# A change to a kernel

A Trainium2 kernel in raw Bass. Each change is traced through the code before it is run; then its result is given, and at the end why.

## The inputs

From the reference program:

~~~python
D_MODEL = 2048
BATCH = 1
SEQ = 256
DEPTH = 1
HEAD_DIM = 128
N_HEAD_SLOTS = 8
DILATED_GROUPS = ((128, 1), (512, 4), (2048, 16))
N_GROUPS = len(DILATED_GROUPS)
ATTN_WIDTH = N_HEAD_SLOTS * HEAD_DIM
POOL_WINDOWS = (2, 4, 8, 16)
N_POOL_GROUPS = len(POOL_WINDOWS)
POOL_WIDTH = D_MODEL // 2
POOL_GROUP = POOL_WIDTH // N_POOL_GROUPS
N_BRANCHES = 2
SPLIT_SIZES = (N_GROUPS * ATTN_WIDTH,
               N_GROUPS * ATTN_WIDTH,
               N_GROUPS * ATTN_WIDTH,
               ATTN_WIDTH,
               POOL_WIDTH,
               POOL_WIDTH,
               N_BRANCHES * D_MODEL)
IN_WIDTH = sum(SPLIT_SIZES)
DEEPNORM_ALPHA = (2.0 * DEPTH) ** 0.25
DEEPNORM_BETA = (8.0 * DEPTH) ** -0.25
LN_EPS = 1e-5
NEG_INF = -1e30
kernel_name = "hybrid_dilated_attn_pool_gated_deepnorm"
_drawn_inputs = setup_inputs
def setup_inputs(seed: int = 0) -> dict:
    key = jax.random.key(seed)
    ks = jax.random.split(key, 11)
    f32 = jnp.float32
    x = jax.random.normal(ks[0], (BATCH, SEQ, D_MODEL), f32)
    w_in = jax.random.normal(ks[1], (DEPTH, D_MODEL, IN_WIDTH), f32) * D_MODEL ** -0.5
    b_gate = jax.random.normal(ks[2], (DEPTH, N_BRANCHES * D_MODEL), f32) * 0.02
    w_pool = jax.random.normal(ks[3], (DEPTH, N_POOL_GROUPS, POOL_GROUP, POOL_GROUP), f32) * POOL_GROUP ** -0.5
    pool_scale = 1.0 + 0.02 * jax.random.normal(ks[4], (DEPTH, POOL_WIDTH), f32)
    w_proj_attn = jax.random.normal(ks[5], (DEPTH, ATTN_WIDTH, D_MODEL), f32) * ATTN_WIDTH ** -0.5 * DEEPNORM_BETA
    w_proj_pool = jax.random.normal(ks[6], (DEPTH, POOL_WIDTH, D_MODEL), f32) * POOL_WIDTH ** -0.5 * DEEPNORM_BETA
    w_out = jax.random.normal(ks[7], (DEPTH, D_MODEL, D_MODEL), f32) * D_MODEL ** -0.5 * DEEPNORM_BETA
    ln_gamma = 1.0 + 0.02 * jax.random.normal(ks[8], (DEPTH, D_MODEL), f32)
    ln_beta = 0.02 * jax.random.normal(ks[9], (DEPTH, D_MODEL), f32)
    return {"x": x, "w_in": w_in, "b_gate": b_gate, "w_pool": w_pool, "pool_scale": pool_scale,
            "w_proj_attn": w_proj_attn, "w_proj_pool": w_proj_pool, "w_out": w_out,
            "ln_gamma": ln_gamma, "ln_beta": ln_beta}
def setup_inputs(seed=0):
    import zlib
    import numpy as np
    out = dict(_drawn_inputs(seed))
    spreads = {}
    factors = {'b_gate': 8.0,
     'pool_scale': 8.0,
     'w_proj_attn': 3.109,
     'ln_gamma': 2.862,
     'ln_beta': 2.783}
    for name, (base, spread) in spreads.items():
        noise = np.random.default_rng([zlib.crc32(name.encode()), seed]).standard_normal(out[name].shape)
        drawn = base * np.exp(spread * noise) if base else spread * noise
        out[name] = __import__('jax').numpy.asarray(drawn.astype(out[name].dtype))
    for name, factor in factors.items():
        out[name] = (out[name] * factor).astype(out[name].dtype)
    return out
~~~

## The kernel

This version passes the check below. Parts that the changes do not touch are left out, as marked.

~~~python
from contextlib import ExitStack
import numpy as np
import concourse.bass as bass
from concourse import mybir
F32 = mybir.dt.float32
F32R = mybir.dt.float32r
ALU = mybir.AluOpType
ACT = mybir.ActivationFunctionType
P = 128
SEQ = 256
D_MODEL = 2048
HEADS = 8
HEAD_DIM = 128
DILATED = ((128, 1), (512, 4), (2048, 16))
GROUPS = len(DILATED)
POOL_WINDOWS = (2, 4, 8, 16)
POOL_GROUP = 256
POOL_WIDTH = D_MODEL // 2
POOL_TILES = POOL_WIDTH // P
POOL_STEPS = 4
POOL_COEFS = POOL_STEPS + 1
LN_EPS = 1e-5
ALPHA = 2.0 ** 0.25
SCALE = HEAD_DIM ** -0.5
NEG_INF = -1e30
TT = SEQ // P
KT = D_MODEL // P
OT = D_MODEL // P
HALF = KT // 2
CHUNK = KT * P
RING = 3
AHEAD = 2
WARM_UP = 8
KEEP_UP = 10
PIECES = tuple((k, k + 2) for k in range(0, KT, 2))
ABREAST = RING
SIDE_BY_SIDE = 5
BY_CHUNK = 3
APART = (ABREAST - 1, ABREAST)
PIECE_COLS = SEQ + ABREAST * P
A_STEPS, A_CHUNKS = HEADS, 12
B_STEPS, B_CHUNKS = 4, 12
A_BANKED = A_CHUNKS - GROUPS
POOL_MAP = A_STEPS * A_CHUNKS
B_FIRST = POOL_MAP + 1
C_FIRST = B_FIRST + B_STEPS * B_CHUNKS
CHUNKS = C_FIRST + OT
BLOCK = 512
ROWS = 5
BLOCKS = D_MODEL // BLOCK
BLOCK_CHUNKS = OT // BLOCKS
BLOCK_KT = KT // BLOCK_CHUNKS
FROM = 1
V_FIRST, Z_ATTN, U_POOL, Z_POOL = 6, 9, 10, 11
SCORES_AFTER, SOFTMAX_SUM, PT_AFTER, PT_SPLIT = 6, 7, 8, 9
assert V_FIRST % RING == 0 and GROUPS == RING
KEYS = SEQ + (GROUPS - 1) * P
PT_BANKS = 2
PAD = 16
LINE = 512
FIRST_TOGETHER, A_TOGETHER, B_TOGETHER = 2, 1, 1
assert all(dilation % TT == 0 for _, dilation in DILATED[1:])
TOKENS = np.arange(SEQ).reshape(P, TT).T.reshape(-1)
def banked(n, j):
    if n == 0:
        return j - min(max(j - V_FIRST, 0), GROUPS)
    return A_STEPS * A_BANKED + n - B_FIRST + j
def banked_per(n):
    return A_BANKED if n == 0 else B_CHUNKS
def layer_kernel(nc, first_d, x_d, stream_d, bias_d, scale_d, gamma_d, rows_d, row_kind_d, ident_d, mask_d,
                 coef_d, inv_d, beta_d, out_d):
    with ExitStack() as ctx:
        def sem(name):
            return ctx.enter_context(nc.semaphore(name))
        def psum(name, shape):
            return ctx.enter_context(nc.psum_tensor(name, shape, F32))
        arena = ctx.enter_context(nc.sbuf_tensor("arena", [P, 206 * 256], F32))
# ... lines 78 to 80 left out
        def place(at, items):
            made = []
            for name, shape, dt in items:
                made.append(nc.alloc_sbuf_tensor_at(name, [P] + shape, dt, offset=at))
                at += 4 * int(np.prod(shape))
            return at, made
# ... lines 87 to 105 left out
        at, (szp, corr, gate_f, th_gate, gate, mixed_f, sum_f) = place(at_szp, [
            ("szp", [POOL_TILES, SEQ], F32), ("corr", [2, SEQ], F32), ("gate_f", [2, SEQ], F32),
            ("th_gate", [2, SEQ], F32), ("gate", [2, SEQ], F32), ("mixed_f", [SEQ], F32),
            ("sum_f", [SEQ], F32)])
        at_phase = at
        end_a, (q_hi, q_lo, keys, v_hi, v_lo, mask, s_sb, pt, mixed_corr, silu_za,
                qk_f, u_pad, pool_a, pool_b, inv) = place(at_phase, [
                    ("q_hi", [GROUPS, SEQ], F32R), ("q_lo", [GROUPS, SEQ], F32R),
                    ("keys", [GROUPS, 2, SEQ], F32R),
                    ("v_hi", [TT, GROUPS * P], F32R),
                    ("v_lo", [TT, GROUPS * P], F32R), ("mask", [TT, KEYS], F32),
# ... lines 117 to 137 left out
        proj_ps = psum("proj_ps", [P, 2, 512])
        attn_ps = psum("attn_ps", [P, 4 * 512])
        value_ps = psum("value_ps", [P, 512])
        mixed_ps = psum("mixed_ps", [P, 512])
        v_ps = (attn_ps[:, 1536:1536 + GROUPS * P], value_ps[:, 0:GROUPS * P])
        proj_pair = attn_ps[:, 0:1024].rearrange("p (b c) -> p b c", b=2)
        def block_sum(c, t):
            return (value_ps, mixed_ps)[t] if c % 2 == 0 else attn_ps[:, (2 + t) * 512:(3 + t) * 512]
        HALF_BLOCK = BLOCK // 2
# ... lines 147 to 160 left out
        lo_split = sem("lo_split")
        chunk_done = sem("chunk_done")
        act_evac = sem("act_evac")
        tanh_done = sem("tanh_done")
        proj_free = sem("proj_free")
# ... lines 166 to 171 left out
        v_hi_done = sem("v_hi_done")
        v_split = sem("v_split")
        pt_ready = sem("pt_ready")
        pt_hi_done = sem("pt_hi_done")
        pt_split = sem("pt_split")
# ... lines 177 to 181 left out
        pool_ready = sem("pool_ready")
        yp_f_ready = sem("yp_f_ready")
        yp_hi_done = sem("yp_hi_done")
        yp_split = sem("yp_split")
# ... lines 186 to 199 left out
        N_CONSTS = 6
        CONSTS = 16 * N_CONSTS
# ... lines 202 to 223 left out
        def apart(j):
            return attn_ps[:, (j - APART[0]) * 512:(j - APART[0] + 1) * 512]
# ... lines 226 to 255 left out
        def _(pe):
            mm, turn = nc.tensor.matmul, nc.tensor.transpose
            ring_hi = w_hi[:, :, :].rearrange("p r c -> p (r c)")
            ring_lo = w_lo[:, :, :].rearrange("p r c -> p (r c)")
            def product(out, a_hi, a_lo, b_hi, b_lo, first=True, last=True):
                mm(out, a_hi, b_hi, start=first, stop=False)
                mm(out, a_hi, b_lo, start=False, stop=False)
                return mm(out, a_lo, b_hi, start=False, stop=last)
# ... lines 264 to 273 left out
            def chunk(n, j, i, per, moving, together=A_TOGETHER):
                slot = (n + j) % RING
                for half in range(2):
                    pe.wait_ge(lo_split, 2 * (n + j) + half + 1 + i * (2 * per))
                    for k in range(half * HALF, (half + 1) * HALF, together):
                        done = k_tiles(slot, range(k, k + together), moving)
                done.then_inc(chunk_done, 1)
            def next_bank(n, j, i):
                pe.wait_ge(proj_free, FROM + banked(n, j) + i * banked_per(n))
            def from_x(bank):
                return lambda k: (proj_ps[:, bank, :], xt[:, k, :, :], k == 0, k == KT - 1)
# ... lines 285 to 298 left out
            def first_chunks():
                for q in range(SIDE_BY_SIDE):
                    for n in range(ABREAST):
                        first_part(n, q)
                for n in range(ABREAST):
                    for q in range(SIDE_BY_SIDE, len(PIECES)):
                        done = first_part(n, q)
                    done.then_inc(chunk_done, 1)
            def scores(i):
                pe.wait_ge(qk_split, i * (2 * GROUPS) + 2 * GROUPS)
                pe.wait_ge(pt_split, FROM + i * PT_BANKS)
                for t in range(TT):
                    q = slice(t * P, (t + 1) * P)
                    out = attn_ps[:, t * 512:(t + 1) * 512].rearrange("p (a c) -> p a c", a=2)
                    for g in range(1, GROUPS):
                        cols = slice((g - 1) * P, g * P)
                        mm(out[:, :, cols], q_hi[:, g, q], keys[:, g, :, q], start=True, stop=False)
                        mm(out[:, 1, cols], q_lo[:, g, q], keys[:, g, 0, q], start=False, stop=True)
                for t in range(TT):
                    q = slice(t * P, (t + 1) * P)
                    done = product(attn_ps[:, 1024 + t * SEQ:1024 + (t + 1) * SEQ], q_hi[:, 0, q], q_lo[:, 0, q],
                                   keys[:, 0, 0, :], keys[:, 0, 1, :])
                done.then_inc(scores_ready, 1)
            def turn_probs(i):
                pe.wait_ge(consts_landed, CONSTS)
                pe.wait_ge(probs_ready, i * 2 + 2)
                for kt in range(TT):
                    for t in range(TT):
                        done = turn(attn_ps[:, kt * SEQ + t * P:kt * SEQ + (t + 1) * P],
                                    s_sb[:, t, kt * P:(kt + 1) * P], ident[:, :])
                done.then_inc(pt_ready, 1)
                for g in range(1, GROUPS):
                    for t in range(TT):
                        done = turn(attn_ps[:, g * SEQ + SEQ + t * P:g * SEQ + SEQ + (t + 1) * P],
                                    s_sb[:, t, (g + 1) * P:(g + 2) * P], ident[:, :])
                done.then_inc(pt_ready, 1)
            def values(j, i):
                n = V_FIRST + j
                pe.wait_ge(lo_split, 2 * n + 2 + i * (2 * A_CHUNKS))
                if j == 0:
                    pe.wait_ge(v_split, FROM + i * TT)
                before, upto = j * KT // GROUPS, (j + 1) * KT // GROUPS
                for k in range(before, upto):
                    cols = slice(k * GROUPS * P, (k + 1) * GROUPS * P)
                    for t in range(TT):
                        tokens = slice(t * P, (t + 1) * P)
                        done = product(v_ps[t][:, :], xt[:, k, 0, tokens], xt[:, k, 1, tokens],
                                       ring_hi[:, cols], ring_lo[:, cols], k == 0, k == KT - 1)
                    if j > 0 and k == before:
                        done.then_inc(chunk_done, 1)
                if j == GROUPS - 1:
                    done.then_inc(chunk_done, 1)
            def mix(i):
                pe.wait_ge(pt_split, FROM + i * PT_BANKS + PT_BANKS)
                pe.wait_ge(v_split, FROM + i * TT + TT)
                pe.wait_ge(mixed_free, FROM + i)
                out = mixed_ps[:, :].rearrange("p (a q) -> p a q", a=2)
                tiles = [(0, 0)] + [(g, kt) for g in range(1, GROUPS) for kt in range(TT)] + [(0, 1)]
                for g, kt in tiles:
                    v = slice(g * P, (g + 1) * P)
                    if g == 0:
                        queries, bank, cols = slice(0, SEQ), 0, slice(kt * SEQ, (kt + 1) * SEQ)
                    else:
                        queries, bank = slice(kt * P, (kt + 1) * P), 1
                        cols = slice((g - 1) * SEQ + kt * P, (g - 1) * SEQ + (kt + 1) * P)
                    mm(out[:, :, queries], v_hi[:, kt, v], pt[:, bank, :, cols],
                       start=(g, kt) == tiles[0], stop=False)
                    done = mm(out[:, 1, queries], v_lo[:, kt, v], pt[:, bank, 0, cols],
                              start=False, stop=(g, kt) == tiles[-1])
                done.then_inc(mixed_ready, 1)
# ... lines 369 to 372 left out
            def pool_map():
                pe.wait_ge(lo_split, 2 * POOL_MAP + 2)
                pe.wait_ge(pool_split, POOL_TILES)
                slot = POOL_MAP % RING
                for g in range(POOL_TILES // 2):
                    for m in range(2):
                        for kk in range(2):
                            cols = slice((g * 2 + kk) * POOL_GROUP + m * P, (g * 2 + kk) * POOL_GROUP + (m + 1) * P)
                            last = product(attn_ps[:, g * 512 + m * SEQ:g * 512 + (m + 1) * SEQ],
                                           w_hi[:, slot, cols], w_lo[:, slot, cols],
                                           p_hi[:, 2 * g + kk, :], p_lo[:, 2 * g + kk, :],
                                           first=(kk == 0), last=(kk == 1))
                    last.then_inc(pool_ready if g < POOL_TILES // 2 - 1 else chunk_done, 1)
            def head(i, first):
                for j in range(A_CHUNKS):
                    if first and j < ABREAST:
                        if j == 0:
                            first_chunks()
                    elif V_FIRST <= j < V_FIRST + GROUPS:
                        values(j - V_FIRST, i)
                    elif first and j in APART:
                        chunk(0, j, i, A_CHUNKS, lambda k: (apart(ABREAST), xt[:, k, :, :], k == 0, k == KT - 1),
                              FIRST_TOGETHER)
                    else:
                        chunk(0, j, i, A_CHUNKS, from_x(j % 2), FIRST_TOGETHER if first and j < V_FIRST else A_TOGETHER)
                    if not (first and j < ABREAST):
                        next_bank(0, j, i)
                    if j == SCORES_AFTER:
                        scores(i)
                    if j == PT_AFTER:
                        turn_probs(i)
            head(0, True)
            mix(0)
            with pe.Fori(1, A_STEPS - 1) as i:
                head(i, False)
                mix(i)
            head(A_STEPS - 1, False)
# ... lines 410 to 470 left out
        def _(act):
# ... lines 472 to 475 left out
            def split_hi(n, j, i, per):
                landed(act, n, j, i, per)
                if n or j >= RING or per:
                    act.wait_ge(chunk_done, FROM + n + j - AHEAD + i * per)
                for half in range(2):
                    hi_part((n + j) % RING, half)
            def correction(n, j, i, per, pair=False, own_bank=False):
                act.wait_ge(chunk_done, FROM + n + j + 1 + i * per)
                if pair:
                    act.wait_ge(proj_free, FROM + banked(n, j) - 2 + i * banked_per(n))
                    activation(corr_pair[:, :, :], proj_pair[:, :, SEQ:2 * SEQ], ACT.Copy).then_inc(act_evac, 1)
                else:
                    b = (n + j) % 2
                    source = (apart(j) if own_bank else proj_ps[:, b, :])[:, SEQ:2 * SEQ]
                    activation(corr[:, b, :], source, ACT.Copy).then_inc(act_evac, 1)
                act.wait_ge(proj_free, FROM + banked(n, j) + i * banked_per(n))
            for q, (before, upto) in enumerate(PIECES):
                act.wait_ge(piece_landed[q], 16)
# ... lines 494 to 499 left out
            def exp_probs(i):
                act.wait_ge(max_ready, i + 1)
                for t in range(TT):
                    activation(s_sb[:, t, :], s_sb[:, t, :], ACT.Exp, bias=nmax[:, t:t + 1], scale=SCALE,
                               accum_out=den[:, t:t + 1]).then_inc(exp_done, 1)
            def v_hi_parts(i):
                act.wait_ge(chunk_done, FROM + V_FIRST + GROUPS + i * A_CHUNKS)
                for t in range(TT):
                    activation(v_hi[:, t, :], v_ps[t][:, :], ACT.Copy).then_inc(v_hi_done, 1)
            def head(i, first):
                for j in range(A_CHUNKS):
                    if j == SOFTMAX_SUM:
                        exp_probs(i)
                    if j == PT_SPLIT:
                        for b in range(PT_BANKS):
                            act.wait_ge(pt_ready, i * PT_BANKS + b + 1)
                            activation(pt[:, b, 0, :], attn_ps[:, b * 512:(b + 1) * 512],
                                       ACT.Copy).then_inc(pt_hi_done, 1)
                    if not first or j > 0:
                        split_hi(0, j + AHEAD, i, A_CHUNKS)
                    if j == V_FIRST + GROUPS - 1:
                        v_hi_parts(i)
                    if j == Z_ATTN:
                        act.wait_ge(proj_free, FROM + banked(0, j) + i * A_BANKED)
                    if not V_FIRST <= j < V_FIRST + GROUPS:
                        correction(0, j, i, A_CHUNKS, own_bank=first and j in APART)
                    if j in (Z_ATTN, Z_POOL):
                        act.wait_ge(proj_free, FROM + banked(0, j) + 1 + i * A_BANKED)
                        z = int(j == Z_POOL)
                        activation(th_gate[:, z, :], gate_f[:, z, :], ACT.Tanh, scale=0.5).then_inc(tanh_done, 1)
            def mix_correction(i):
                act.wait_ge(mixed_ready, i + 1)
                activation(mixed_corr[:, :], mixed_ps[:, SEQ:2 * SEQ], ACT.Copy).then_inc(mixed_corr_done, 1)
            head(0, True)
            mix_correction(0)
            with act.Fori(1, A_STEPS - 1) as i:
                head(i, False)
                mix_correction(i)
            head(A_STEPS - 1, False)
            split_hi(POOL_MAP, AHEAD, 0, 0)
            act.wait_ge(chunk_done, FROM + POOL_MAP + 1)
            act.dma_start(res[:, :, :], x_d).then_inc(tail_landed, 16)
            mix_correction(A_STEPS - 1)
            for g in range(POOL_TILES // 2):
                act.wait_ge(yp_f_ready, g + 1)
                activation(yp[:, 2 * g:2 * g + 2, 0, :],
                           yp_f[:, g % 2, :].rearrange("p (m s) -> p m s", m=2), ACT.Copy).then_inc(yp_hi_done, 1)
            act.wait_ge(bias_ready, 1)
            with act.Fori(0, B_STEPS) as i:
# ... lines 549 to 578 left out
        def _(dve):
# ... lines 580 to 585 left out
                def add(self, ins):
                    ins.then_inc(vec, 1)
                    self.count += 1
                def link(self, ins):
                    self.add(ins)
                    self.ready()
# ... lines 592 to 594 left out
            def lo_part(slot, half):
                cols = slice(half * HALF * P, (half + 1) * HALF * P)
                tt(w_lo[:, slot, cols], w_raw[:, slot, cols], w_hi[:, slot, cols].bitcast(F32),
                   ALU.subtract).then_inc(lo_split, 1)
            def split_lo(n, j, i, per):
                slot = (n + j) % RING
                for half in range(2):
                    dve.wait_ge(hi_split, 2 * (n + j) + half + 1 + i * (2 * per))
                    lo_part(slot, half)
            def halves_summed(dst, n, j, i, own_bank=False):
                dve.wait_ge(act_evac, banked(n, j) + 1 + i * banked_per(n))
                source = (apart(j) if own_bank else proj_ps[:, (n + j) % 2, :])[:, 0:SEQ]
                tt(dst, source, corr[:, (n + j) % 2, :], ALU.add).then_inc(proj_free, 1)
            def freed(n, j, i):
                dve.wait_ge(proj_free, FROM + banked(n, j) + 1 + i * banked_per(n))
            nc.vector.memset(zeros[:, :].bitcast(F32), 0.0).then_inc(zeros_ready, 1)
            for q, (before, upto) in enumerate(PIECES):
# ... lines 612 to 623 left out
            def sigmoid(z, count, i, per):
                dve.wait_ge(tanh_done, count + i * per)
                chain.link(ts(gate[:, z, :], th_gate[:, z, :], 0.5, 0.5, ALU.mult, ALU.add))
# ... lines 627 to 645 left out
            def normalise(i):
                dve.wait_ge(exp_done, i * 2 + 2)
                chain.link(nc.vector.reciprocal(rden[:, 0:2], den[:, 0:2]))
                for t in range(TT):
                    ts(s_sb[:, t, :], s_sb[:, t, :], rden[:, t:t + 1], None, ALU.mult).then_inc(probs_ready, 1)
# ... lines 651 to 666 left out
            def in_halves(row):
                return row.rearrange("p (n a) -> p a n", a=TT)
            def tile_of(t, tile):
                return t[:, bass.ds(tile, 1), :].rearrange("p a s -> p (a s)")
            def split(src, parts, tile, signal):
                both = parts[:, bass.ds(tile, 1), :, :].rearrange("p a b s -> p (a b) s")
                chain.link(copy(both[:, 0, :], src))
                tt(both[:, 1, :], src, both[:, 0, :].bitcast(F32), ALU.subtract).then_inc(signal, 1)
            per_a = 28
            start_a = chain.count
            def head(i, first):
                for j in range(A_CHUNKS):
                    if j == SOFTMAX_SUM:
                        normalise(i)
                    if j == PT_SPLIT:
                        for b in range(PT_BANKS):
                            dve.wait_ge(pt_hi_done, i * PT_BANKS + b + 1)
                            tt(pt[:, b, 1, :], attn_ps[:, b * 512:(b + 1) * 512],
                               pt[:, b, 0, :].bitcast(F32), ALU.subtract).then_inc(pt_split, 1)
                    if j == Z_POOL:
                        freed(0, U_POOL, i)
                        pool(i)
                    if not first or j > 0:
                        split_lo(0, j + AHEAD, i, A_CHUNKS)
                    if j < V_FIRST:
                        g = j // 2
                        hi, lo = ((q_hi[:, g, :], q_lo[:, g, :]), (keys[:, g, 0, :], keys[:, g, 1, :]))[j % 2]
                        halves_summed(qk_f[:, j % 2, :], 0, j, i, own_bank=first and j in APART)
                        freed(0, j, i)
                        chain.link(copy(hi, qk_f[:, j % 2, :]))
                        tt(lo, qk_f[:, j % 2, :], hi.bitcast(F32),
                           ALU.subtract).then_inc(qk_split, 1)
                    if j == SCORES_AFTER:
                        masked_max(i)
                    if j == Z_ATTN:
                        halves_summed(gate_f[:, 0, :], 0, j, i)
                        sigmoid(0, 1, i, 2)
                        chain.add(tt(silu_za[:, :], gate_f[:, 0, :], gate[:, 0, :], ALU.mult))
                    if j == V_FIRST + GROUPS - 1:
                        for t in range(TT):
                            dve.wait_ge(v_hi_done, i * TT + t + 1)
                            tt(v_lo[:, t, :], v_ps[t][:, :], v_hi[:, t, :].bitcast(F32),
                               ALU.subtract).then_inc(v_split, 1)
                    if j == U_POOL:
                        dve.wait_ge(act_evac, banked(0, j) + 1 + i * banked_per(0))
                        main, rest = (row.rearrange("p (a n) -> p a n", a=TT)
                                      for row in (proj_ps[:, j % 2, 0:SEQ], corr[:, j % 2, :]))
                        tt(in_halves(u_pad[:, PAD:PAD + SEQ]), main, rest, ALU.add).then_inc(proj_free, 1)
                    if j == Z_POOL:
                        halves_summed(gate_f[:, 1, :], 0, j, i)
                        sigmoid(1, 2, i, 2)
                        chain.add(stt(out=tile_of(szp, i), in0=gate_f[:, 1, :],
                                      scalar=pool_scale[:, bass.ds(i, 1)], in1=gate[:, 1, :],
                                      op0=ALU.mult, op1=ALU.mult))
            def gated_mix(i):
                dve.wait_ge(mixed_corr_done, i + 1)
                tt(mixed_f[:, :], mixed_ps[:, 0:SEQ], mixed_corr[:, :], ALU.add).then_inc(mixed_free, 1)
                dve.wait_ge(mixed_free, FROM + i + 1)
                chain.link(tt(mixed_f[:, :], mixed_f[:, :], silu_za[:, :], ALU.mult))
                split(mixed_f[:, :], ya, i, y_split)
            head(0, True)
            gated_mix(0)
            assert chain.count - start_a == per_a, chain.count - start_a
            chain.count, chain.per = start_a, per_a
            with dve.Fori(1, A_STEPS - 1) as i:
                chain.i = i
                head(i, False)
                gated_mix(i)
            assert chain.count - start_a == per_a, chain.count - start_a
            chain.count, chain.i = start_a, A_STEPS - 1
            head(A_STEPS - 1, False)
# ... lines 738 to 740 left out
            assert chain.count - start_a == per_a, chain.count - start_a
            chain.count, chain.per = start_a + per_a * A_STEPS, 0
            for g in range(POOL_TILES // 2):
                if g < POOL_TILES // 2 - 1:
                    dve.wait_ge(pool_ready, g + 1)
                else:
                    dve.wait_ge(chunk_done, FROM + POOL_MAP + 1)
                if g >= 2:
                    dve.wait_ge(yp_split, g - 1)
                tt(yp_f[:, g % 2, :], attn_ps[:, g * 512:(g + 1) * 512],
                   szp[:, 2 * g:2 * g + 2, :].rearrange("p a s -> p (a s)"), ALU.mult).then_inc(yp_f_ready, 1)
                if g % 2 == 1:
                    for b in (g - 1, g):
                        dve.wait_ge(yp_hi_done, b + 1)
# ... lines 755 to 894 left out
def _tiles(w):
    k, n = w.shape
    return w.reshape(k // P, P, n // P, P).transpose(2, 1, 0, 3)
def _stream(w_in, w_pool, w_proj_attn, w_proj_pool, w_out):
    cols = _tiles(w_in)
    qkv = GROUPS * HEADS
    z_attn, u_pool, z_pool = 3 * qkv, 3 * qkv + HEADS, 3 * qkv + HEADS + POOL_TILES
    gates = z_pool + POOL_TILES
    stream = np.empty((CHUNKS, P, CHUNK), np.float32)
    n = 0
    for h in range(HEADS):
        order = [part * qkv + g * HEADS + h for g in range(GROUPS) for part in range(2)]
        order += [None] * GROUPS + [z_attn + h, u_pool + h, z_pool + h]
# ... lines 908 to 910 left out
        values = cols[2 * qkv + h:3 * qkv:HEADS].transpose(1, 2, 0, 3).reshape(P, GROUPS, CHUNK)
        stream[n + V_FIRST:n + V_FIRST + GROUPS] = values.transpose(1, 0, 2)
        n += A_CHUNKS
    stream[n] = w_pool.reshape(4, 2, P, POOL_GROUP).transpose(2, 0, 1, 3).reshape(P, CHUNK)
    n += 1
    attn, pool = _tiles(w_proj_attn), _tiles(w_proj_pool)
    last = w_out.reshape(BLOCK_CHUNKS, BLOCK_KT, P, BLOCKS, BLOCK).transpose(3, 0, 2, 1, 4)
    for d in range(OT):
        stream[n] = cols[gates + d].reshape(P, CHUNK)
# ... lines 920 to 928 left out
def kernel(x, w_in, b_gate, w_pool, pool_scale, w_proj_attn, w_proj_pool, w_out, ln_gamma, ln_beta):
# ... lines 930 to 936 left out
    stream = _stream(w_in, w_pool, w_proj_attn, w_proj_pool, w_out)
# ... lines 938 to 954 left out
    args = [nc.dram_tensor(k, v.shape, mybir.dt.from_np(v.dtype), kind="ExternalInput").ap()
            for k, v in arrays.items()]
    args.append(nc.dram_tensor("out_rows", (TT, P, D_MODEL), F32, kind="ExternalOutput").ap())
# ... lines 958 to 963 left out
~~~

## The check

Each version is built for the chip and then run in the instruction-level simulator with its race detector on. The run must end, and the outputs must be finite and agree with the reference within bounds. A version can fail by a data race, a semaphore race, a deadlock, NaN or inf, wrong values, a read of memory that it has not written, or a refusal by the build. The simulator fills memory that was never written with NaN and refuses most reads of bytes that still belong to an earlier tile.

## Change 1, to the kernel above

~~~diff
--- before.py
+++ after.py
@@ -38,10 +38,28 @@
 BY_CHUNK = 3
 APART = (ABREAST - 1, ABREAST)
 PIECE_COLS = SEQ + ABREAST * P
-A_STEPS, A_CHUNKS = HEADS, 12
+A_STEPS = HEADS
 B_STEPS, B_CHUNKS = 4, 12
-A_BANKED = A_CHUNKS - GROUPS
-POOL_MAP = A_STEPS * A_CHUNKS
+QK, V_GROUP, V_CHUNKS, V_TILES = 2 * GROUPS, 4, 4, 6
+A_BANKED = QK + 3
+def groups_by(h):
+    return -(-GROUPS * (h + 1) // V_GROUP)
+def has_values(h):
+    return groups_by(h) > groups_by(h - 1)
+def a_chunks(h):
+    return A_BANKED + V_CHUNKS * has_values(h)
+def z_attn_at(h):
+    return a_chunks(h) - 3
+START = [sum(a_chunks(h) for h in range(before)) for before in range(A_STEPS + 1)]
+POOL_MAP = START[A_STEPS]
+BANKED = [A_BANKED * h + (j if j < QK else max(j - (a_chunks(h) - A_BANKED), QK))
+          for h in range(A_STEPS) for j in range(a_chunks(h))]
+MAP_ORDER = (2, 3, 0, 1)
+def value_runs(group):
+    first = group * V_GROUP % V_TILES
+    fits = min(V_GROUP, V_TILES - first)
+    runs = [(0, first, fits)] + ([(fits, 0, V_GROUP - fits)] if fits < V_GROUP else [])
+    return [tuple(P * tile for tile in run) for run in runs]
 B_FIRST = POOL_MAP + 1
 C_FIRST = B_FIRST + B_STEPS * B_CHUNKS
 CHUNKS = C_FIRST + OT
@@ -51,9 +69,8 @@
 BLOCK_CHUNKS = OT // BLOCKS
 BLOCK_KT = KT // BLOCK_CHUNKS
 FROM = 1
-V_FIRST, Z_ATTN, U_POOL, Z_POOL = 6, 9, 10, 11
 SCORES_AFTER, SOFTMAX_SUM, PT_AFTER, PT_SPLIT = 6, 7, 8, 9
-assert V_FIRST % RING == 0 and GROUPS == RING
+VALUE_PARTS = [TT * sum(len(value_runs(g)) for g in range(before)) for before in range(groups_by(A_STEPS - 1) + 1)]
 KEYS = SEQ + (GROUPS - 1) * P
 PT_BANKS = 2
 PAD = 16
@@ -62,11 +79,13 @@
 assert all(dilation % TT == 0 for _, dilation in DILATED[1:])
 TOKENS = np.arange(SEQ).reshape(P, TT).T.reshape(-1)
 def banked(n, j):
-    if n == 0:
-        return j - min(max(j - V_FIRST, 0), GROUPS)
-    return A_STEPS * A_BANKED + n - B_FIRST + j
+    c = n + j
+    return BANKED[c] if c < POOL_MAP else A_STEPS * A_BANKED + c - B_FIRST
+def bank_of(n, j):
+    c = n + j
+    return BANKED[c] % 2 if c < POOL_MAP else c % 2
 def banked_per(n):
-    return A_BANKED if n == 0 else B_CHUNKS
+    return B_CHUNKS
 def layer_kernel(nc, first_d, x_d, stream_d, bias_d, scale_d, gamma_d, rows_d, row_kind_d, ident_d, mask_d,
                  coef_d, inv_d, beta_d, out_d):
     with ExitStack() as ctx:
@@ -112,8 +131,8 @@
                 qk_f, u_pad, pool_a, pool_b, inv) = place(at_phase, [
                     ("q_hi", [GROUPS, SEQ], F32R), ("q_lo", [GROUPS, SEQ], F32R),
                     ("keys", [GROUPS, 2, SEQ], F32R),
-                    ("v_hi", [TT, GROUPS * P], F32R),
-                    ("v_lo", [TT, GROUPS * P], F32R), ("mask", [TT, KEYS], F32),
+                    ("v_hi", [TT, V_TILES * P], F32R),
+                    ("v_lo", [TT, V_TILES * P], F32R), ("mask", [TT, KEYS], F32),
                     ("s_sb", [TT, KEYS], F32), ("pt", [PT_BANKS, 2, 512], F32R),
                     ("mixed_corr", [SEQ], F32), ("silu_za", [SEQ], F32),
                     ("qk_f", [2, SEQ], F32), ("u_pad", [PAD + SEQ], F32), ("pool_a", [PAD + SEQ], F32),
@@ -139,7 +158,7 @@
         attn_ps = psum("attn_ps", [P, 4 * 512])
         value_ps = psum("value_ps", [P, 512])
         mixed_ps = psum("mixed_ps", [P, 512])
-        v_ps = (attn_ps[:, 1536:1536 + GROUPS * P], value_ps[:, 0:GROUPS * P])
+        v_ps = (attn_ps[:, 1536:1536 + V_GROUP * P], value_ps[:, 0:V_GROUP * P])
         proj_pair = attn_ps[:, 0:1024].rearrange("p (b c) -> p b c", b=2)
         def block_sum(c, t):
             return (value_ps, mixed_ps)[t] if c % 2 == 0 else attn_ps[:, (2 + t) * 512:(3 + t) * 512]
@@ -255,8 +274,6 @@
         @block.tensor
         def _(pe):
             mm, turn = nc.tensor.matmul, nc.tensor.transpose
-            ring_hi = w_hi[:, :, :].rearrange("p r c -> p (r c)")
-            ring_lo = w_lo[:, :, :].rearrange("p r c -> p (r c)")
             def product(out, a_hi, a_lo, b_hi, b_lo, first=True, last=True):
                 mm(out, a_hi, b_hi, start=first, stop=False)
                 mm(out, a_hi, b_lo, start=False, stop=False)
@@ -332,30 +349,28 @@
                         done = turn(attn_ps[:, g * SEQ + SEQ + t * P:g * SEQ + SEQ + (t + 1) * P],
                                     s_sb[:, t, (g + 1) * P:(g + 2) * P], ident[:, :])
                 done.then_inc(pt_ready, 1)
-            def values(j, i):
-                n = V_FIRST + j
-                pe.wait_ge(lo_split, 2 * n + 2 + i * (2 * A_CHUNKS))
-                if j == 0:
-                    pe.wait_ge(v_split, FROM + i * TT)
-                before, upto = j * KT // GROUPS, (j + 1) * KT // GROUPS
-                for k in range(before, upto):
-                    cols = slice(k * GROUPS * P, (k + 1) * GROUPS * P)
+            def values(c, i):
+                group, n = groups_by(i) - 1, START[i] + QK + c
+                if c == 0:
+                    pe.wait_ge(v_split, FROM + VALUE_PARTS[group])
+                for kk in range(BLOCK_KT):
+                    k, cols = c * BLOCK_KT + kk, slice(kk * BLOCK, (kk + 1) * BLOCK)
+                    if kk % 2 == 0:
+                        pe.wait_ge(lo_split, 2 * n + kk // 2 + 1)
                     for t in range(TT):
                         tokens = slice(t * P, (t + 1) * P)
                         done = product(v_ps[t][:, :], xt[:, k, 0, tokens], xt[:, k, 1, tokens],
-                                       ring_hi[:, cols], ring_lo[:, cols], k == 0, k == KT - 1)
-                    if j > 0 and k == before:
-                        done.then_inc(chunk_done, 1)
-                if j == GROUPS - 1:
-                    done.then_inc(chunk_done, 1)
+                                       w_hi[:, n % RING, cols], w_lo[:, n % RING, cols], k == 0, k == KT - 1)
+                done.then_inc(chunk_done, 1)
             def mix(i):
                 pe.wait_ge(pt_split, FROM + i * PT_BANKS + PT_BANKS)
-                pe.wait_ge(v_split, FROM + i * TT + TT)
+                pe.wait_ge(v_split, FROM + VALUE_PARTS[groups_by(i)])
                 pe.wait_ge(mixed_free, FROM + i)
                 out = mixed_ps[:, :].rearrange("p (a q) -> p a q", a=2)
                 tiles = [(0, 0)] + [(g, kt) for g in range(1, GROUPS) for kt in range(TT)] + [(0, 1)]
                 for g, kt in tiles:
-                    v = slice(g * P, (g + 1) * P)
+                    tile = (i * GROUPS + g) % V_TILES
+                    v = slice(tile * P, (tile + 1) * P)
                     if g == 0:
                         queries, bank, cols = slice(0, SEQ), 0, slice(kt * SEQ, (kt + 1) * SEQ)
                     else:
@@ -373,8 +388,11 @@
             def pool_map():
                 pe.wait_ge(lo_split, 2 * POOL_MAP + 2)
                 pe.wait_ge(pool_split, POOL_TILES)
+                pe.wait_ge(v_split, FROM + VALUE_PARTS[-1])
                 slot = POOL_MAP % RING
-                for g in range(POOL_TILES // 2):
+                for g in MAP_ORDER:
+                    if g == 0:
+                        pe.wait_ge(pt_split, FROM + A_STEPS * PT_BANKS)
                     for m in range(2):
                         for kk in range(2):
                             cols = slice((g * 2 + kk) * POOL_GROUP + m * P, (g * 2 + kk) * POOL_GROUP + (m + 1) * P)
@@ -382,31 +400,32 @@
                                            w_hi[:, slot, cols], w_lo[:, slot, cols],
                                            p_hi[:, 2 * g + kk, :], p_lo[:, 2 * g + kk, :],
                                            first=(kk == 0), last=(kk == 1))
-                    last.then_inc(pool_ready if g < POOL_TILES // 2 - 1 else chunk_done, 1)
+                    last.then_inc(pool_ready if g != MAP_ORDER[-1] else chunk_done, 1)
             def head(i, first):
-                for j in range(A_CHUNKS):
+                for j in range(a_chunks(i)):
+                    n = START[i] + j
                     if first and j < ABREAST:
                         if j == 0:
                             first_chunks()
-                    elif V_FIRST <= j < V_FIRST + GROUPS:
-                        values(j - V_FIRST, i)
+                    elif QK <= j < z_attn_at(i):
+                        values(j - QK, i)
                     elif first and j in APART:
-                        chunk(0, j, i, A_CHUNKS, lambda k: (apart(ABREAST), xt[:, k, :, :], k == 0, k == KT - 1),
+                        chunk(n, 0, 0, 0, lambda k: (apart(ABREAST), xt[:, k, :, :], k == 0, k == KT - 1),
                               FIRST_TOGETHER)
                     else:
-                        chunk(0, j, i, A_CHUNKS, from_x(j % 2), FIRST_TOGETHER if first and j < V_FIRST else A_TOGETHER)
+                        chunk(n, 0, 0, 0, from_x(bank_of(n, 0)), FIRST_TOGETHER if first and j < QK else A_TOGETHER)
                     if not (first and j < ABREAST):
-                        next_bank(0, j, i)
+                        next_bank(n, 0, 0)
                     if j == SCORES_AFTER:
                         scores(i)
                     if j == PT_AFTER:
                         turn_probs(i)
-            head(0, True)
-            mix(0)
-            with pe.Fori(1, A_STEPS - 1) as i:
-                head(i, False)
-                mix(i)
-            head(A_STEPS - 1, False)
+                    if j == 0 and i > 0 and not has_values(i - 1):
+                        mix(i - 1)
+            for i in range(A_STEPS):
+                head(i, i == 0)
+                if has_values(i):
+                    mix(i)
             pool_map()
             mix(A_STEPS - 1)
             next_bank(B_FIRST, 0, 0)
@@ -485,8 +504,8 @@
                     act.wait_ge(proj_free, FROM + banked(n, j) - 2 + i * banked_per(n))
                     activation(corr_pair[:, :, :], proj_pair[:, :, SEQ:2 * SEQ], ACT.Copy).then_inc(act_evac, 1)
                 else:
-                    b = (n + j) % 2
-                    source = (apart(j) if own_bank else proj_ps[:, b, :])[:, SEQ:2 * SEQ]
+                    b = bank_of(n, j)
+                    source = (apart(n + j) if own_bank else proj_ps[:, b, :])[:, SEQ:2 * SEQ]
                     activation(corr[:, b, :], source, ACT.Copy).then_inc(act_evac, 1)
                 act.wait_ge(proj_free, FROM + banked(n, j) + i * banked_per(n))
             for q, (before, upto) in enumerate(PIECES):
@@ -503,45 +522,51 @@
                     activation(s_sb[:, t, :], s_sb[:, t, :], ACT.Exp, bias=nmax[:, t:t + 1], scale=SCALE,
                                accum_out=den[:, t:t + 1]).then_inc(exp_done, 1)
             def v_hi_parts(i):
-                act.wait_ge(chunk_done, FROM + V_FIRST + GROUPS + i * A_CHUNKS)
+                act.wait_ge(chunk_done, FROM + START[i] + z_attn_at(i))
                 for t in range(TT):
-                    activation(v_hi[:, t, :], v_ps[t][:, :], ACT.Copy).then_inc(v_hi_done, 1)
+                    for source, dst, width in value_runs(groups_by(i) - 1):
+                        activation(v_hi[:, t, dst:dst + width], v_ps[t][:, source:source + width],
+                                   ACT.Copy).then_inc(v_hi_done, 1)
+            def pt_hi_parts(i):
+                for b in range(PT_BANKS):
+                    act.wait_ge(pt_ready, i * PT_BANKS + b + 1)
+                    activation(pt[:, b, 0, :], attn_ps[:, b * 512:(b + 1) * 512],
+                               ACT.Copy).then_inc(pt_hi_done, 1)
             def head(i, first):
-                for j in range(A_CHUNKS):
+                for j in range(a_chunks(i)):
+                    n = START[i] + j
                     if j == SOFTMAX_SUM:
                         exp_probs(i)
                     if j == PT_SPLIT:
-                        for b in range(PT_BANKS):
-                            act.wait_ge(pt_ready, i * PT_BANKS + b + 1)
-                            activation(pt[:, b, 0, :], attn_ps[:, b * 512:(b + 1) * 512],
-                                       ACT.Copy).then_inc(pt_hi_done, 1)
+                        pt_hi_parts(i)
+                    if j == 0 and i > 0 and not has_values(i - 1):
+                        pt_hi_parts(i - 1)
                     if not first or j > 0:
-                        split_hi(0, j + AHEAD, i, A_CHUNKS)
-                    if j == V_FIRST + GROUPS - 1:
+                        split_hi(n, AHEAD, 0, 0)
+                    if j == z_attn_at(i) - 1 and has_values(i):
                         v_hi_parts(i)
-                    if j == Z_ATTN:
-                        act.wait_ge(proj_free, FROM + banked(0, j) + i * A_BANKED)
-                    if not V_FIRST <= j < V_FIRST + GROUPS:
-                        correction(0, j, i, A_CHUNKS, own_bank=first and j in APART)
-                    if j in (Z_ATTN, Z_POOL):
-                        act.wait_ge(proj_free, FROM + banked(0, j) + 1 + i * A_BANKED)
-                        z = int(j == Z_POOL)
+                    if not QK <= j < z_attn_at(i):
+                        correction(n, 0, 0, 0, own_bank=first and j in APART)
+                    if j in (z_attn_at(i), z_attn_at(i) + 2):
+                        act.wait_ge(proj_free, FROM + banked(n, 0) + 1)
+                        z = int(j > z_attn_at(i))
                         activation(th_gate[:, z, :], gate_f[:, z, :], ACT.Tanh, scale=0.5).then_inc(tanh_done, 1)
+                    if j == 0 and i > 0 and not has_values(i - 1):
+                        mix_correction(i - 1)
             def mix_correction(i):
                 act.wait_ge(mixed_ready, i + 1)
                 activation(mixed_corr[:, :], mixed_ps[:, SEQ:2 * SEQ], ACT.Copy).then_inc(mixed_corr_done, 1)
-            head(0, True)
-            mix_correction(0)
-            with act.Fori(1, A_STEPS - 1) as i:
-                head(i, False)
-                mix_correction(i)
-            head(A_STEPS - 1, False)
+            for i in range(A_STEPS):
+                head(i, i == 0)
+                if has_values(i):
+                    mix_correction(i)
+            pt_hi_parts(A_STEPS - 1)
             split_hi(POOL_MAP, AHEAD, 0, 0)
             act.wait_ge(chunk_done, FROM + POOL_MAP + 1)
             act.dma_start(res[:, :, :], x_d).then_inc(tail_landed, 16)
             mix_correction(A_STEPS - 1)
-            for g in range(POOL_TILES // 2):
-                act.wait_ge(yp_f_ready, g + 1)
+            for n, g in enumerate(MAP_ORDER):
+                act.wait_ge(yp_f_ready, n + 1)
                 activation(yp[:, 2 * g:2 * g + 2, 0, :],
                            yp_f[:, g % 2, :].rearrange("p (m s) -> p m s", m=2), ACT.Copy).then_inc(yp_hi_done, 1)
             act.wait_ge(bias_ready, 1)
@@ -603,8 +628,8 @@
                     lo_part(slot, half)
             def halves_summed(dst, n, j, i, own_bank=False):
                 dve.wait_ge(act_evac, banked(n, j) + 1 + i * banked_per(n))
-                source = (apart(j) if own_bank else proj_ps[:, (n + j) % 2, :])[:, 0:SEQ]
-                tt(dst, source, corr[:, (n + j) % 2, :], ALU.add).then_inc(proj_free, 1)
+                source = (apart(n + j) if own_bank else proj_ps[:, bank_of(n, j), :])[:, 0:SEQ]
+                tt(dst, source, corr[:, bank_of(n, j), :], ALU.add).then_inc(proj_free, 1)
             def freed(n, j, i):
                 dve.wait_ge(proj_free, FROM + banked(n, j) + 1 + i * banked_per(n))
             nc.vector.memset(zeros[:, :].bitcast(F32), 0.0).then_inc(zeros_ready, 1)
@@ -672,86 +697,90 @@
                 both = parts[:, bass.ds(tile, 1), :, :].rearrange("p a b s -> p (a b) s")
                 chain.link(copy(both[:, 0, :], src))
                 tt(both[:, 1, :], src, both[:, 0, :].bitcast(F32), ALU.subtract).then_inc(signal, 1)
-            per_a = 28
-            start_a = chain.count
+            def pt_lo_parts(i):
+                for b in range(PT_BANKS):
+                    dve.wait_ge(pt_hi_done, i * PT_BANKS + b + 1)
+                    tt(pt[:, b, 1, :], attn_ps[:, b * 512:(b + 1) * 512],
+                       pt[:, b, 0, :].bitcast(F32), ALU.subtract).then_inc(pt_split, 1)
+            def v_lo_parts(i):
+                group = groups_by(i) - 1
+                done = VALUE_PARTS[group]
+                for t in range(TT):
+                    for source, dst, width in value_runs(group):
+                        done += 1
+                        dve.wait_ge(v_hi_done, done)
+                        tt(v_lo[:, t, dst:dst + width], v_ps[t][:, source:source + width],
+                           v_hi[:, t, dst:dst + width].bitcast(F32), ALU.subtract).then_inc(v_split, 1)
             def head(i, first):
-                for j in range(A_CHUNKS):
+                z_attn = z_attn_at(i)
+                for j in range(a_chunks(i)):
+                    n = START[i] + j
                     if j == SOFTMAX_SUM:
                         normalise(i)
                     if j == PT_SPLIT:
-                        for b in range(PT_BANKS):
-                            dve.wait_ge(pt_hi_done, i * PT_BANKS + b + 1)
-                            tt(pt[:, b, 1, :], attn_ps[:, b * 512:(b + 1) * 512],
-                               pt[:, b, 0, :].bitcast(F32), ALU.subtract).then_inc(pt_split, 1)
-                    if j == Z_POOL:
-                        freed(0, U_POOL, i)
+                        pt_lo_parts(i)
+                    if j == 0 and i > 0 and not has_values(i - 1):
+                        pt_lo_parts(i - 1)
+                    if j == z_attn + 2:
+                        freed(n - 1, 0, 0)
                         pool(i)
                     if not first or j > 0:
-                        split_lo(0, j + AHEAD, i, A_CHUNKS)
-                    if j < V_FIRST:
+                        split_lo(n, AHEAD, 0, 0)
+                    if j < QK:
                         g = j // 2
                         hi, lo = ((q_hi[:, g, :], q_lo[:, g, :]), (keys[:, g, 0, :], keys[:, g, 1, :]))[j % 2]
-                        halves_summed(qk_f[:, j % 2, :], 0, j, i, own_bank=first and j in APART)
-                        freed(0, j, i)
+                        halves_summed(qk_f[:, j % 2, :], n, 0, 0, own_bank=first and j in APART)
+                        freed(n, 0, 0)
                         chain.link(copy(hi, qk_f[:, j % 2, :]))
                         tt(lo, qk_f[:, j % 2, :], hi.bitcast(F32),
                            ALU.subtract).then_inc(qk_split, 1)
+                    if j == z_attn:
+                        halves_summed(gate_f[:, 0, :], n, 0, 0)
+                        sigmoid(0, 1, i, 2)
+                        chain.add(tt(silu_za[:, :], gate_f[:, 0, :], gate[:, 0, :], ALU.mult))
                     if j == SCORES_AFTER:
                         masked_max(i)
-                    if j == Z_ATTN:
-                        halves_summed(gate_f[:, 0, :], 0, j, i)
-                        sigmoid(0, 1, i, 2)
-                        chain.add(tt(silu_za[:, :], gate_f[:, 0, :], gate[:, 0, :], ALU.mult))
-                    if j == V_FIRST + GROUPS - 1:
-                        for t in range(TT):
-                            dve.wait_ge(v_hi_done, i * TT + t + 1)
-                            tt(v_lo[:, t, :], v_ps[t][:, :], v_hi[:, t, :].bitcast(F32),
-                               ALU.subtract).then_inc(v_split, 1)
-                    if j == U_POOL:
-                        dve.wait_ge(act_evac, banked(0, j) + 1 + i * banked_per(0))
+                    if j == z_attn - 1 and has_values(i):
+                        v_lo_parts(i)
+                    if j == z_attn + 1:
+                        dve.wait_ge(act_evac, banked(n, 0) + 1)
                         main, rest = (row.rearrange("p (a n) -> p a n", a=TT)
-                                      for row in (proj_ps[:, j % 2, 0:SEQ], corr[:, j % 2, :]))
+                                      for row in (proj_ps[:, bank_of(n, 0), 0:SEQ], corr[:, bank_of(n, 0), :]))
                         tt(in_halves(u_pad[:, PAD:PAD + SEQ]), main, rest, ALU.add).then_inc(proj_free, 1)
-                    if j == Z_POOL:
-                        halves_summed(gate_f[:, 1, :], 0, j, i)
+                    if j == z_attn + 2:
+                        halves_summed(gate_f[:, 1, :], n, 0, 0)
                         sigmoid(1, 2, i, 2)
                         chain.add(stt(out=tile_of(szp, i), in0=gate_f[:, 1, :],
                                       scalar=pool_scale[:, bass.ds(i, 1)], in1=gate[:, 1, :],
                                       op0=ALU.mult, op1=ALU.mult))
+                    if j == 0 and i > 0 and not has_values(i - 1):
+                        gated_mix(i - 1)
             def gated_mix(i):
                 dve.wait_ge(mixed_corr_done, i + 1)
                 tt(mixed_f[:, :], mixed_ps[:, 0:SEQ], mixed_corr[:, :], ALU.add).then_inc(mixed_free, 1)
                 dve.wait_ge(mixed_free, FROM + i + 1)
                 chain.link(tt(mixed_f[:, :], mixed_f[:, :], silu_za[:, :], ALU.mult))
                 split(mixed_f[:, :], ya, i, y_split)
-            head(0, True)
-            gated_mix(0)
-            assert chain.count - start_a == per_a, chain.count - start_a
-            chain.count, chain.per = start_a, per_a
-            with dve.Fori(1, A_STEPS - 1) as i:
-                chain.i = i
-                head(i, False)
-                gated_mix(i)
-            assert chain.count - start_a == per_a, chain.count - start_a
-            chain.count, chain.i = start_a, A_STEPS - 1
-            head(A_STEPS - 1, False)
+            for i in range(A_STEPS):
+                head(i, i == 0)
+                if has_values(i):
+                    gated_mix(i)
+            pt_lo_parts(A_STEPS - 1)
             split_lo(POOL_MAP, AHEAD, 0, 0)
             ts(half_bias[:, :], gate_bias[:, :], 0.5, None, ALU.mult).then_inc(bias_ready, 1)
             gated_mix(A_STEPS - 1)
-            assert chain.count - start_a == per_a, chain.count - start_a
-            chain.count, chain.per = start_a + per_a * A_STEPS, 0
-            for g in range(POOL_TILES // 2):
-                if g < POOL_TILES // 2 - 1:
-                    dve.wait_ge(pool_ready, g + 1)
+            for n, g in enumerate(MAP_ORDER):
+                if n < len(MAP_ORDER) - 1:
+                    dve.wait_ge(pool_ready, n + 1)
                 else:
                     dve.wait_ge(chunk_done, FROM + POOL_MAP + 1)
-                if g >= 2:
-                    dve.wait_ge(yp_split, g - 1)
+                if n >= 2:
+                    dve.wait_ge(yp_split, n - 1)
                 tt(yp_f[:, g % 2, :], attn_ps[:, g * 512:(g + 1) * 512],
                    szp[:, 2 * g:2 * g + 2, :].rearrange("p a s -> p (a s)"), ALU.mult).then_inc(yp_f_ready, 1)
-                if g % 2 == 1:
-                    for b in (g - 1, g):
-                        dve.wait_ge(yp_hi_done, b + 1)
+                if n % 2 == 1:
+                    for before, b in ((n - 1, MAP_ORDER[n - 1]), (n, g)):
+                        dve.wait_ge(yp_hi_done, before + 1)
                         tt(yp[:, 2 * b:2 * b + 2, 1, :], yp_f[:, b % 2, :].rearrange("p (m s) -> p m s", m=2),
                            yp[:, 2 * b:2 * b + 2, 0, :].bitcast(F32), ALU.subtract).then_inc(yp_split, 1)
             per_b = 4 * 5
@@ -904,13 +933,16 @@
     n = 0
     for h in range(HEADS):
         order = [part * qkv + g * HEADS + h for g in range(GROUPS) for part in range(2)]
-        order += [None] * GROUPS + [z_attn + h, u_pool + h, z_pool + h]
+        order += [None] * (a_chunks(h) - A_BANKED) + [z_attn + h, u_pool + h, z_pool + h]
         for j, tile in enumerate(order):
             if tile is not None:
                 stream[n + j] = cols[tile].reshape(P, CHUNK)
-        values = cols[2 * qkv + h:3 * qkv:HEADS].transpose(1, 2, 0, 3).reshape(P, GROUPS, CHUNK)
-        stream[n + V_FIRST:n + V_FIRST + GROUPS] = values.transpose(1, 0, 2)
-        n += A_CHUNKS
+        if has_values(h):
+            group = range(V_GROUP * (groups_by(h) - 1), V_GROUP * groups_by(h))
+            values = cols[[2 * qkv + tile % GROUPS * HEADS + tile // GROUPS for tile in group]]
+            values = values.transpose(1, 2, 0, 3).reshape(P, V_CHUNKS, CHUNK)
+            stream[n + QK:n + QK + V_CHUNKS] = values.transpose(1, 0, 2)
+        n += a_chunks(h)
     stream[n] = w_pool.reshape(4, 2, P, POOL_GROUP).transpose(2, 0, 1, 3).reshape(P, CHUNK)
     n += 1
     attn, pool = _tiles(w_proj_attn), _tiles(w_proj_pool)
~~~

### Trace

**Step 1, hunks in order.**
- Constants: `A_CHUNKS` goes. `a_chunks(h)` is 13 or 9; `START`, `POOL_MAP`, `BANKED`, `MAP_ORDER` and `value_runs` appear.
- `V_FIRST`, `Z_ATTN` and the rest give way to `QK` and `z_attn_at`; `VALUE_PARTS` is added.
- `banked` reads a table and `bank_of` is new.
- `v_hi`, `v_lo` grow from 3 to 6 tiles; `v_ps` widens to 512 columns.
- PE: `values` takes one chunk per 4 k tiles; `mix` indexes a tile ring; `pool_map` is reordered; `head` is unrolled, with `mix` deferred after short heads.
- ACT: `correction`, `v_hi_parts`, `pt_hi_parts`, `head`, and the yp loop.
- DVE: `halves_summed`, `pt_lo_parts`, `v_lo_parts`, `head`, chain bookkeeping, and the yp loop.
- `_stream`: value packing.

**Step 2, the tables.** `groups_by` for h=0..7 is 1,2,3,3,4,5,6,6, and `groups_by(-1)` is 0. Heads 3 and 7 have no values. `START` = 0,13,26,39,48,61,74,87,96, so `POOL_MAP` is 96 and `B_FIRST` 97, both as before. `VALUE_PARTS` = 0,2,6,8,10,14,16.

**Step 3, can a projection bank be rewritten early?** `BANKED` in a 13-chunk head is 0..5, then 6 for j=6..9, then 6,7,8 for j=10..12. In a 9-chunk head it is 0..8. With `FROM` = 1, `next_bank` after banked k waits for k frees, so k-1 is free and k+1 may take its bank. Head 0: chunk 5 is in bank 1 and z_attn is banked 6 in bank 0; banked 4 is free already. Head 3: z_attn is 33 in bank 1, and chunk 44 waited for 32 frees, which covers banked 31. Last: banked 71 is bank 1, then `next_bank(B_FIRST, 0, 0)` waits for all 72. No early rewrite.

**Step 4, the removed `if j == Z_ATTN` wait in ACT.** It protected `corr`, since chunks 5 and 9 both used half 1. Now `correction` uses `bank_of`. Z_attn in head 0 writes half 0, last read for banked 4, and the correction of chunk 5 ended with `proj_free` at FROM+5. That covers 0..4, so the wait is not needed.

**Step 5, own banks in head 0.** `apart(n + j)` with n=2,3 and j=0 gives attn banks 0 and 1. PE writes chunk 3 to `apart(ABREAST)`, bank 1, which matches. `scores(0)` overwrites them only after six `qk_split` increments.

**Step 6, value chunks.** `BLOCK_KT` is 4; chunk c covers k=4c..4c+3, 512 columns each. kk=0,1 lie in half 0 (columns 0..1023) and wait for `2 * n + 1`; kk=2,3 wait for `2 * n + 2`. These are the two increments of `split_lo`. Output is 512 fp32, exactly one bank: attn bank 3 and `value_ps`. One matmul output of 512 fp32 is the limit that the Trainium skill's PSUM page gives. Start is at k=0 and stop at k=15 per bank, with no other group in those banks. The packed stream, `[4,p,16,128]` transposed to `[p,16,4,128]`, has that same order, and tile t selects group t%3, head t//3.

**Step 7, does the value ring overwrite live tiles?** Group 0 fills slots 0..3; group 1 fills 4,5,0,1; group 2 fills 2..5; then this repeats. Head 1 reads tiles 3,4,5 while group 1 replaces slots 0,1, read by `mix(0)`. ACT passed `mix_correction(0)` (a `mixed_ready` wait) before `v_hi_parts(1)`, and DVE passed `gated_mix(0)`. Group 3 in head 4 replaces slots 0..3, and slot 3 is read by `mix(3)`. On ACT `mix_correction(3)` stands at j=0, `v_hi_parts(4)` at j=9; DVE is alike. Head 5 reads slots 3,4,5, and tile 15 survives group 4 (slots 4,5,0,1). Head 7 reads 3,4,5 from group 5.

**Step 8, value counts.** Group 1 makes 2 runs for 2 token tiles, so 4 increments, 2→6. DVE waits `v_hi_done` at 3,4,5,6. `mix(1)` waits 1+6; `values(0,2)` waits 1+6. `mix(3)` waits 1+8, complete since head 2. `v_hi_parts(0)` waits for chunk_done 1+10, the end of chunk 9, the last value chunk.

**Step 9, deadlock in short head 3?** PE j=6: chunk 45, scores. DVE j=6: split, sum, sigmoid after ACT's tanh, then `masked_max`. ACT's tanh at j=6 waits only for the sum and precedes `exp_probs` at j=7. PE j=8: chunk 47 needs the split made at j=6, and `next_bank` needs 35-1 frees, made at DVE j=7 after `normalise`. `turn_probs` needs `normalise`, already issued. Head 4 j=0: ACT `pt_hi_parts(3)`, `split_hi` of 50 (needs chunk 47), correction 48, `mix_correction(3)`. DVE: `pt_lo_parts(3)`, split, sum, `gated_mix(3)`. PE: chunk 48 (split at j=7), 36 → banked 35 freed at DVE j=8, then `mix(3)` on `pt_split` 1+8. Each wait points backwards; no cycle.

**Step 10, deferred data.** `silu_za` of head 3 is read by `gated_mix(3)` before head 4 writes it at j=10. `pt` for head 3 is written after `mix_correction(2)`; `pt` for head 4 after `mix_correction(3)`. `scores(4)` waits `pt_split` 1+8 before rewriting banks 0 and 1. `masked_max(4)` reuses `s_sb` after the transposes signalled `pt_ready`.

**Step 11, pool map.** g=2 writes bank 2, whose score reads precede `probs_ready` of head 7, already waited on by `turn_probs`. g=3 writes bank 3, after `v_split` 1+16. g=0 waits `pt_split` 1+16, which DVE issues right after head 7 and before `gated_mix(7)`; PE does not wait in turn on that. g=1 follows and carries `chunk_done`. DVE meets no PE write in its bank.

**Step 12, yp loop.** Pairs (n,g): (0,2),(1,3),(2,0),(3,1); `yp_f` slot is g%2 = 0,1,0,1. n=2 waits `yp_split` 1 and n=3 waits 2, after both of the first pair's reads. `yp_hi_done` is counted by n, in ACT's order. The consumer's wait on `yp_split` is left out; only a partial wait would feel the new tile order.

**Step 13, the chain.** Without the loop, `count` simply grows; the starting `per` must be 0, as head 0 ran before `per_a` was set. Silu at head 3 j=6 is followed by many links before its use.

**Step 14, space and unseen lines.** The value tiles add 6144 bytes per partition. The other placements are left out, so no total can be formed. Overlays of later buffers are also unseen. The ring loader and `landed` are unseen; both must accept flat chunk numbers, as they already did for `POOL_MAP` with per 0.

**Step 15, weighing.** No printed line shows a fault. The riskiest new access is group 3 overwriting slot 3 beside the deferred `mix(3)`; ACT's `mix_correction(i - 1)` at j=0 closes it. The remaining doubt is the unseen layout and the `yp_split` consumer. The forecast is a pass.

Verdict before the run: it passes the check (chance of passing: 84 in 100).

### Result

The version failed with a data race.

~~~text
PsumBankConflict: PSUM bank conflict (core 0): DVE READ(attn_ps) and the earlier Activation READ(attn_ps) both use PSUM bank 5, partitions 0-31, and nothing orders them: the earlier instruction is Activation instruction #97 and engine DVE is only synchronized with Activation instructions through #96.
Prior Instruction I-5026 : ACT Activation out=[dt.float32r@v_hi_81_set:[[1536, 128], [1, 256]]] in=[dt.float32@attn_ps_set+1792:[[2048, 128], [1, 256]], 0, 1, 0] func=ActivationFunctionType.Copy  update:S[v_hi_done]++1
Current Instruction I-6182 : DVE TensorTensor wait:S[v_hi_done]>=3 out=[dt.float32r@v_lo_82_set+512:[[1536, 128], [1, 256]]] in=[dt.float32@attn_ps_set+1536:[[2048, 128], [1, 256]], dt.float32@v_hi_81_set+512:[[1536, 128], [1, 256]]] op=AluOpType.subtract  update:S[v_split]++1
~~~

## Trying a fix

The message names bank 5: the prior instruction is ACT's copy from `attn_ps_set+1792`, and the current one is DVE's subtract from `attn_ps_set+1536` into `v_lo` at 512, waiting for `v_hi_done>=3`. Both lie in `v_ps[0]`. For group 1, `value_runs` gives (0, 512, 256) and (256, 0, 256), and `VALUE_PARTS[1]` is 2. ACT's first copy raises the count to 3; DVE then reads columns 0..255 while ACT's second copy, which would make 4, reads columns 256..511. Disjoint columns still share a bank. The change's `done += 1` inside the run loop set this off; one run per token tile hid it before. DVE must wait for all runs of a token tile. Token tiles use different banks, so one wait per `t` suffices; `value_runs(4)` is cured too, and `pt_lo_parts` already pairs whole banks.

~~~diff
--- before.py
+++ after.py
@@ -705,9 +705,8 @@
             def v_lo_parts(i):
                 group = groups_by(i) - 1
-                done = VALUE_PARTS[group]
+                runs = value_runs(group)
                 for t in range(TT):
-                    for source, dst, width in value_runs(group):
-                        done += 1
-                        dve.wait_ge(v_hi_done, done)
+                    dve.wait_ge(v_hi_done, VALUE_PARTS[group] + (t + 1) * len(runs))
+                    for source, dst, width in runs:
                         tt(v_lo[:, t, dst:dst + width], v_ps[t][:, source:source + width],
                            v_hi[:, t, dst:dst + width].bitcast(F32), ALU.subtract).then_inc(v_split, 1)
~~~

For group 1 the waits become 4 and 6, so both ACT reads of a value bank end before DVE's first read there. Groups with one run keep their old counts, and `v_split` still rises once per run. ACT never waits for DVE between its runs, so no deadlock arises. A fault hidden behind this one, in the left-out layout or a partial wait on `yp_split`, is the remaining risk; a pass is likely. Chance of passing: 83 in 100.

The patched version passed the check.

The pass confirms the cause: with the waits at 4 and 6 for group 1, no conflict is left, and no second fault showed in this check; the patched version was not run on a chip. The patch cures the fault. It gives up only the overlap of DVE's first subtract with ACT's second copy from the same bank, which was the fault itself. The printed lines show no other place to mend.

## Why change 1 failed

The deciding rule is in the Trainium skill (PSUM), and the message agrees: two engines must not access one bank and quadrant at once, even for two reads of disjoint columns. Before the change, ACT read each value bank with one instruction, so DVE's wait on that copy covered the whole bank; t = 0 and t = 1 lie in different banks.

A chip would be exposed too: the skill reports `PSUM_COLLISION` and wrong read data for ScalarE and VectorE reads that overlap. This kernel on a chip: not run.

The trace in hindsight. Step 8 wrote down the failing waits, "DVE waits `v_hi_done` at 3,4,5,6", and checked them only as counts. It assumed that a wait covering the `v_hi` slice being subtracted also covers the bank. Step 6 had found each `v_ps[t]` to be exactly one bank, but nothing asked which engines read it at once. Step 7 followed the same split runs but looked only at SBUF tiles, and step 11 considered only PE writes against DVE.

Step 9 also miscounts: with `banked` 35, `next_bank` waits for `FROM + 35`, which is 35 frees, the last for banked 34, not "35-1 frees". No deadlock follows from it, and the patched version ran to its end. Step 15's choice of the slot 3 overwrite as the riskiest access missed the PSUM side, and its "No printed line shows a fault" is false.

To carry over. When a change splits one PSUM evacuation into several instructions that each signal, check that each of them is ordered against every access that a second engine makes to the same bank and quadrant, not just the one whose slice that engine uses; disjoint columns and read against read still conflict.
